# A change to a kernel

A Trainium2 kernel in Tile for eight cores. Each change is traced through the code before it is run; then its result is given, and at the end why.

## The inputs

From the reference program:

~~~python
D_MODEL = 1024
BATCH = 1
SEQ = 1024
DEPTH = 1
GRID_W = 64
CTX_LEN = 256
EPS = 1e-6
GLA_HEADS = 4
GLA_DK = D_MODEL // (2 * GLA_HEADS)
GLA_DV = D_MODEL // GLA_HEADS
GLA_WIDTH = GLA_HEADS * GLA_DV
GLA_RANK = 16
GLA_TAU = 16.0
GLA_CHUNK = 64
DIFF_DK = 64
DIFF_DV = 2 * DIFF_DK
DIFF_HEADS = D_MODEL // DIFF_DV
DIFF_WIDTH = DIFF_HEADS * DIFF_DV
Q_BLOCK = 128
ROPE_BASE = 10000.0
ROPE_AXIS_DIM = DIFF_DK // 2
IN_SIZES = (GLA_HEADS * GLA_DK, GLA_HEADS * GLA_DK, GLA_WIDTH, GLA_WIDTH, 2 * GLA_RANK,
            DIFF_HEADS * 2 * DIFF_DK, DIFF_HEADS * 2 * DIFF_DK, DIFF_WIDTH, DIFF_WIDTH,
            D_MODEL, D_MODEL)
IN_WIDTH = sum(IN_SIZES)
kernel_name = 'hybrid_gla_diffattn_gated_parallel_block'
_drawn_inputs = setup_float32
def setup_float32(seed: int = 0) -> dict:
    key = jax.random.key(0)
    ks = jax.random.split(key, 17)
    nrm = lambda k, shape, s: jax.random.normal(k, shape, jnp.float32) * s
    return {
        'x': nrm(ks[0], (BATCH, SEQ, D_MODEL), 1.0),
        'c': nrm(ks[1], (BATCH, D_MODEL), 1.0),
        'ctx': nrm(ks[2], (BATCH, CTX_LEN, D_MODEL), 1.0),
        'c_ctx': nrm(ks[3], (D_MODEL,), 1.0),
        'w_ada': nrm(ks[4], (DEPTH, D_MODEL, 3 * D_MODEL), D_MODEL ** -0.5),
        'b_ada': nrm(ks[5], (DEPTH, 3 * D_MODEL), 0.02),
        'w_in': nrm(ks[6], (DEPTH, D_MODEL, IN_WIDTH), D_MODEL ** -0.5),
        'gla_w_decay': nrm(ks[7], (DEPTH, 2, GLA_RANK, GLA_HEADS * GLA_DK), GLA_RANK ** -0.5),
        'gla_b_decay': nrm(ks[8], (DEPTH, 2, GLA_HEADS * GLA_DK), 0.1),
        'gla_norm': 1.0 + nrm(ks[9], (DEPTH, GLA_DV), 0.02),
        'diff_q_norm': 1.0 + nrm(ks[10], (DEPTH, DIFF_DK), 0.02),
        'diff_k_norm': 1.0 + nrm(ks[11], (DEPTH, DIFF_DK), 0.02),
        'diff_lambda': nrm(ks[12], (DEPTH, 4, DIFF_DK), 0.1),
        'diff_norm': 1.0 + nrm(ks[13], (DEPTH, DIFF_DV), 0.02),
        'w_br_gla': nrm(ks[14], (DEPTH, GLA_WIDTH, D_MODEL), GLA_WIDTH ** -0.5),
        'w_br_diff': nrm(ks[15], (DEPTH, DIFF_WIDTH, D_MODEL), DIFF_WIDTH ** -0.5),
        'w_out': nrm(ks[16], (DEPTH, D_MODEL, D_MODEL), D_MODEL ** -0.5),
    }
def setup_float32(seed=0):
    import zlib
    import numpy as np
    out = dict(_drawn_inputs(seed))
    spreads = {}
    factors = {'ctx': 2.682,
     'gla_b_decay': 4.365,
     'gla_norm': 8.0,
     'diff_q_norm': 8.0,
     'diff_k_norm': 8.0,
     'diff_lambda': 8.0,
     'diff_norm': 8.0}
    for name, (base, spread) in spreads.items():
        noise = np.random.default_rng([zlib.crc32(name.encode()), seed]).standard_normal(out[name].shape)
        drawn = base * np.exp(spread * noise) if base else spread * noise
        out[name] = __import__('jax').numpy.asarray(drawn.astype(out[name].dtype))
    for name, factor in factors.items():
        out[name] = (out[name] * factor).astype(out[name].dtype)
    return out
def setup_inputs():
    return {k: jnp.asarray(v).astype(jnp.bfloat16) for k, v in setup_float32(0).items()}
~~~

## The kernel

This version passes the check below. Lines that stand in the diff are not repeated here, as marked.

~~~python
import contextlib
import math
import numpy as np
import ml_dtypes
import concourse.bass as bass
import concourse.tile as tile
from concourse import mybir
BF = mybir.dt.bfloat16
F32 = mybir.dt.float32
F32R = mybir.dt.float32r
F16 = mybir.dt.float16
AF = mybir.ActivationFunctionType
ALU = mybir.AluOpType
AX = mybir.AxisListType
ALL = ("core_a", "core_b", "hbm")
GROUPS = [list(range(8))]
EPS = 1e-6
LAM_INIT = 0.8 - 0.6 * math.exp(0.0)
def input_shard_spec():
    return {
        "w_ada": (None, None, ALL),
        "b_ada": (None, ALL),
        "gla_w_decay": (None, None, None, ("core_a", "core_b")),
        "gla_b_decay": (None, None, ("core_a", "core_b")),
        "gla_norm": (None, "hbm"),
        "ctx": (None, ALL, None),
    }
def _constants():
    p = np.arange(128)
    ident = np.eye(128, dtype=np.float32)
    d = p % 64
    inv = 10000.0 ** (-np.arange(0, 32, 2, dtype=np.float64) / 32)
    t = np.arange(1024)
    ang = np.where((d < 32)[:, None], (t // 64)[None, :], (t % 64)[None, :]) * inv[d % 16][:, None]
    cos, sin = np.cos(ang), np.sin(ang)
    rot = np.zeros((128, 128), np.float32)
    for o in range(128):
        if o % 32 < 16:
            rot[o + 16, o] = -1.0
        else:
            rot[o - 16, o] = 1.0
    blk = ((p[:, None] // 64) == (p[None, :] // 64)) / 64.0
    j = p[:, None]
    i = p[None, :]
    trif = np.concatenate([(j <= i) * 1.0 - (j <= 63), (j <= 63) * 1.0, np.ones((128, 1))], 1) / 16
    trib = np.concatenate([(j >= i) * 1.0 - (j >= 64), (j >= 64) * 1.0, np.ones((128, 1))], 1) / 16
    mf = (j <= i) * 1.0
    mb = (j >= i) * 1.0
    ones = np.ones((128, 128))
    cb = np.concatenate([ident, rot, blk, trif, trib, ones, mf, mb], 1).astype(ml_dtypes.bfloat16)
    cf = np.concatenate([cos, sin], 1).astype(np.float32)
    return cb, cf
def kernel(tc, ins, outs):
    nc = tc.nc
    out = outs[0]
    cb_np, cf_np = _constants()
    cb_d = nc.inline_tensor(cb_np, name="cb_tab")
    cf_d = nc.inline_tensor(cf_np, name="cf_tab")
    NB = cb_np.shape[1]
    pid = nc.sync.partition_id()
    w_in = ins["w_in"]
    col = lambda n: ins[n][:, :].flatten().rearrange("(p o) -> p o", o=1)
    es = contextlib.ExitStack()
    with es:
        P = es.enter_context(tc.sbuf_pool(name="persist", bufs=1))
        W2 = es.enter_context(tc.sbuf_pool(name="work2", bufs=2))
# ... lines 67 to 75 stand in the diff
        bada = P.tile([128, 3], BF, name="bada")
        xown = P.tile([128, 1024], BF, name="xown")
        xctx = P.tile([32, 1024], BF, name="xctx", tag="tagL")
        nc.scalar.dma_start(out=cc[0:8, :], in_=ins["c"][:, :].flatten().rearrange("(k p) -> k p", p=128))
        nc.sync.dma_start(out=xown[:], in_=ins["x"][0, bass.ds(pid * 128, 128), :])
        nc.scalar.dma_start(out=cb[:, 0:128], in_=cb_d[:, 0:128])
        nc.sync.dma_start(out=xctx[:], in_=ins["ctx"][0, :, :])
        nc.scalar.dma_start(out=cc[8:16, :], in_=ins["c_ctx"][:].rearrange("(k p) -> k p", p=128))
        for hh in range(2):
            nc.sync.dma_start(out=wada[:, hh * 4:hh * 4 + 4, :], in_=ins["w_ada"][0, hh * 512:(hh + 1) * 512, :].rearrange("(k p) c -> p k c", p=128))
        nc.scalar.dma_start(out=bada[:], in_=ins["b_ada"][:, :].flatten().rearrange("(k p) -> p k", p=128))
        ident = cb[:, 0:128]
        blkm = cb[:, 256:384]
        trif = cb[:, 384:514]
        trib = cb[:, 514:644]
        ones = cb[:, 644:772]
        mskf = cb[:, 772:900]
        mskb = cb[:, 900:1028]
        cf = P.tile([128, 2048], F32, name="cf", tag="tagC")
        cosT, sinT = cf[:, 0:1024], cf[:, 1024:2048]
        bulk = []
        def bload(o, i):
            bulk.append(nc.sync.dma_start(out=o, in_=i))
        def wload(name, off, dyn=None, w=128):
            t = P.tile([128, 8, w], BF, name=name, tag=name)
            sl = slice(off, off + w) if dyn is None else bass.ds(dyn * 128 + off, w)
            bload(t[:], w_in[0, :, sl].rearrange("(k p) c -> p k c", p=128))
            return t
# ... lines 104 to 137 stand in the diff
        hraw = [P.tile([128, 8, 4, 160], F16, name=f"hraw{hh}", tag=f"tagA{hh}") for hh in range(2)]
        ssx = P.tile([128, 2], F32, name="ssx")
        nc.vector.memset(ssx[:], 1.0)
        sqa = W2.tile([128, 1024], BF, tag="t2k", name="sqa", bufs=5)
        sqb = W2.tile([128, 1024], BF, tag="t2k", name="sqb", bufs=5)
        nc.scalar.activation(out=sqa[:], in_=xown[:], func=AF.Square, accum_out=ssx[:, 0:1])
        nc.vector.tensor_tensor_reduce(out=sqb[0:32, :], in0=xctx[:], in1=xctx[:], scale=1.0, scalar=0.0, op0=ALU.mult, op1=ALU.add, accum_out=ssx[0:32, 1:2])
        nc.scalar.activation(out=ssx[:], in_=ssx[:], func=AF.Ln, scale=1.0 / 1024, bias=epsc[:, 0:1])
        nc.scalar.activation(out=ssx[:], in_=ssx[:], func=AF.Exp, scale=-0.5)
        dgx = P.tile([128, 128], F16, name="dgx")
        dgc = P.tile([32, 32], F16, name="dgc")
# ... lines 149 to 155 stand in the diff
                nc.tensor.matmul(px[:, o:o + 128], xown[:, k * 128:(k + 1) * 128], dgx[:], start=True, stop=True)
            for kk in range(4):
                k = hh * 4 + kk
# ... lines 159 to 172 stand in the diff
        nc.vector.tensor_copy(out=ccf[:], in_=ccT_ps[:])
        cce = P.tile([128, 16], F32, name="cce")
        nc.scalar.activation(out=cce[:], in_=ccf[:], func=AF.Exp, scale=-1.0)
        nc.vector.tensor_scalar(out=cce[:], in0=cce[:], scalar1=1.0, scalar2=None, op0=ALU.add)
        nc.vector.reciprocal(out=cce[:], in_=cce[:])
        sc = P.tile([128, 2, 8], BF, name="sc")
        nc.vector.tensor_tensor(out=sc[:].rearrange("p a b -> p (a b)"), in0=ccf[:], in1=cce[:], op=ALU.mult)
        mod_ps = bank(F32, (128, 3, 2))
        for jj in range(3):
            for k in range(8):
                nc.tensor.matmul(mod_ps[:, jj, :], wada[:, k, jj * 128:(jj + 1) * 128], sc[:, :, k], start=(k == 0), stop=(k == 7))
        badaf = P.tile([128, 3], F32, name="badaf")
        nc.vector.tensor_copy(out=badaf[:], in_=bada[:])
        mine = P.tile([128, 3, 2], F32, name="mine")
# ... lines 187 to 199 stand in the diff
        shf = P.tile([128, 8, 2], F32, name="shf")
        nc.vector.tensor_copy(out=shf[:], in_=modv[:, 0:8, :])
        hm = [P.tile([128, 8, 4, 128], F16, name=f"hm{hh}", tag=f"tagB{hh}") for hh in range(2)]
        hc = P.tile([128, 8, 256], F16, name="hc")
        for k in range(8):
            hr, ho = hraw[k // 4], hm[k // 4]
            kk = k % 4
            nc.vector.tensor_scalar(out=ho[:, :, kk, 0:128], in0=hr[:, :, kk, 0:128], scalar1=sc1[:, k, 0:1], scalar2=shf[:, k, 0:1], op0=ALU.mult, op1=ALU.add)
            nc.scalar.activation(out=hc[:, k, :].rearrange("p (a b) -> p a b", b=32), in_=hr[:, :, kk, 128:160], func=AF.Identity, scale=sc1[:, k, 1:2], bias=shf[:, k, 1:2])
        def hmov(k, c0, n):
            t = hm[k // 4]
            if c0 >= 1024:
                return hc[:, k, :]
            return t[:, c0 // 128:(c0 + n) // 128, k % 4, :]
        def hstat(k, i):
            t = hm[k // 4]
            if i >= 8:
                return hc[:, k, (i - 8) * 128:(i - 7) * 128]
            return t[:, i, k % 4, :]
# ... lines 219 to 225 stand in the diff
        nc.vector.tensor_scalar(out=gains[:, 2:3], in0=gains[:, 2:3], scalar1=0.5, scalar2=None, op0=ALU.mult)
        nc.vector.tensor_scalar(out=gains[:, 3:4], in0=gains[:, 3:4], scalar1=0.5 * (1.0 - LAM_INIT), scalar2=None, op0=ALU.mult)
        rotr = P.tile([128, 128], F32R, name="rotr")
        nc.vector.tensor_copy(out=rotr[:], in_=cb[:, 128:256])
        def projT(o, w, c0, n):
            for k in range(8):
                nc.tensor.matmul(o, w[:, k, :], hmov(k, c0, n), start=(k == 0), stop=(k == 7))
            return o
        qT = P.tile([128, 1024], F32R, name="qT")
        kT = P.tile([128, 1280], F32R, name="kT")
        rq = P.tile([128, 8, 2], F32, name="rq")
# ... lines 237 to 255 stand in the diff
        for c0, n in ((0, 512), (512, 512), (1024, 256)):
            sq = W2.tile([128, 512], BF, tag="qsq", name="qsq")[:, 0:n]
            nc.scalar.activation(out=sq, in_=kps[:, c0:c0 + n], func=AF.Square)
            ms = bank()[:, 0:n]
            nc.tensor.matmul(ms, blkm, sq, start=True, stop=True)
            nc.scalar.activation(out=rrk[:, c0:c0 + n], in_=ms, func=AF.Ln, bias=epsc[:, 0:1])
# ... lines 262 to 268 stand in the diff
        for c0 in (0, 512):
            sq = W2.tile([128, 512], BF, tag="qsq", name="qsq")
            nc.scalar.activation(out=sq[:], in_=qps[:, c0:c0 + 512], func=AF.Square)
            for s in range(4):
                nc.tensor.matmul(msq[:, c0 // 128 + s, :], sq[:, s * 128:(s + 1) * 128], cb[:, 256:384:64], start=True, stop=True)
# ... lines 274 to 279 stand in the diff
            for s in range(2):
                i = i2 * 2 + s
# ... lines 282 to 292 stand in the diff
            for s in range(2):
# ... lines 294 to 317 stand in the diff
        lsum = P.tile([128, 2], F32, name="lsum")
        nc.vector.tensor_reduce(out=lsum[:], in_=lprod[:], axis=AX.X, op=ALU.add)
        lexp = P.tile([128, 2], F32, name="lexp")
        nc.scalar.activation(out=lexp[:], in_=lsum[:], func=AF.Exp)
        nlam = P.tile([128, 1], F32, name="nlam")
        nc.vector.tensor_tensor(out=nlam[:], in0=lexp[:, 1:2], in1=lexp[:, 0:1], op=ALU.subtract)
        nc.vector.tensor_scalar(out=nlam[:], in0=nlam[:], scalar1=-LAM_INIT, scalar2=None, op0=ALU.add)
        qs = [P.tile([128, 8, 128], BF, name=f"qs{dd}") for dd in range(2)]
        ks = [P.tile([128, 10, 128], BF, name=f"ks{dd}", tag=f"ks{dd}") for dd in range(2)]
        kb = [P.tile([128, 10, 128], BF, name=f"kb{dd}", tag=f"kb{dd}") for dd in range(2)]
        kst = [P.tile([128, 10, 128], BF, name=f"kst{dd}", tag=("tagD", "tagE")[dd]) for dd in range(2)]
        Z = [P.tile([128, 8, 128], BF, name=f"Z{dd}") for dd in range(2)]
        St = [P.tile([128, 128], F32, name=f"St{dd}") for dd in range(2)]
        gT = [P.tile([128, 1024], BF, name=f"gT{n}") for n in range(2)]
        m_send = P.tile([128, 8, 256], BF, name="m_send", tag="Ep0")
        m_recv = P.tile([128, 8, 256], BF, name="m_recv", tag="tagM")
        a_send = P.tile([128, 8, 256], BF, name="a_send")
        a_recv = P.tile([128, 8, 256], BF, name="a_recv", tag="tagF")
        b_send = P.tile([128, 8, 128], BF, name="b_send", tag="En0")
        b_recv = P.tile([128, 8, 128], BF, name="b_recv", tag="En1")
        f2 = lambda t: t.rearrange("p a b -> p (a b)")
        f3 = lambda t: t.rearrange("p (a b) -> p a b", b=128)
        def a2a(dst, src):
            with tc.collective(replica_groups=GROUPS, shared_outs=[dst[:]], sems=1) as c:
                (rv,) = c.sems
                inc = c.remote_dma_broadcast_einops(dst[:], src[:], remote_sem=rv, rearrange="R p S c -> S p R c")
                c.wait_inc(rv, inc, acquire=[dst[:]])
        def gla_k():
            for c0, n in ((1024, 256), (0, 512), (512, 512)):
                ps = projT(bank()[:, 0:n], w_gk, c0, n)
                i0, i1 = c0 // 128, (c0 + n) // 128
                for dd in range(2):
                    nc.vector.tensor_tensor(out=f2(ks[dd][:, i0:i1, :]), in0=ps, in1=f2(En[dd][:, i0:i1, :]), op=ALU.mult)
                    bcol = 127 if dd == 0 else 0
                    for i in range(i0, i1):
                        nc.gpsimd.tensor_scalar(out=kb[dd][:, i, :], in0=ks[dd][:, i, :], scalar1=Ep[dd][:, i, bcol:bcol + 1], scalar2=None, op0=ALU.mult)
        def gla_q():
            for c0 in (0, 512):
                ps = projT(bank()[:], w_gq, c0, 512)
                i0, i1 = c0 // 128, c0 // 128 + 4
                for dd in range(2):
                    nc.vector.scalar_tensor_tensor(out=qs[dd][:, i0:i1, :], in0=f3(ps), scalar=128 ** -0.5, in1=Ep[dd][:, i0:i1, 0:128], op0=ALU.mult, op1=ALU.mult)
        def gla_kt():
            for lo, hi in ((8, 10), (0, 4), (4, 8)):
                for dd in range(2):
                    pt = bank(BF)
                    for i in range(lo, hi):
                        nc.tensor.transpose(pt[:, (i - lo) * 128:(i - lo + 1) * 128], kb[dd][:, i, :], ident)
                    nc.scalar.copy(out=f2(kst[dd][:, lo:hi, :]), in_=pt[:, 0:(hi - lo) * 128])
        orders = [[8, 9, 0, 1, 2, 3, 4, 5, 6, 7], [9, 8, 7, 6, 5, 4, 3, 2, 1, 0]]
        def gla_state(steps):
            for step in steps:
                u = bank(F32, (128, 2, 128)) if step < 9 else None
                for dd in range(2):
                    i = orders[dd][step]
                    if step >= 2:
                        nc.gpsimd.tensor_scalar(out=Z[dd][:, i, :], in0=St[dd][:], scalar1=Ep[dd][:, i, 128:129], scalar2=None, op0=ALU.mult)
                    if step == 9:
                        continue
                    nc.tensor.matmul(u[:, dd, :], kst[dd][:, i, :], V[:, i, 0:128], start=True, stop=True)
                    if step == 0:
                        nc.vector.tensor_copy(out=St[dd][:], in_=u[:, dd, :])
                    else:
                        nc.vector.scalar_tensor_tensor(out=St[dd][:], in0=St[dd][:], scalar=Ep[dd][:, i, 129:130], in1=u[:, dd, :], op0=ALU.mult, op1=ALU.add)
        def gate(w, n):
            for c0 in (0, 512):
                ps = projT(bank()[:], w, c0, 512)
                sg = W2.tile([128, 512], BF, tag="sg", name="sg")
                nc.scalar.activation(out=sg[:], in_=ps, func=AF.Tanh, scale=0.5)
                nc.vector.scalar_tensor_tensor(out=gT[n][:, c0:c0 + 512], in0=sg[:], scalar=1.0, in1=ps, op0=ALU.add, op1=ALU.mult)
        def mix(w, jj):
            for c0 in (0, 512):
                ps = projT(bank()[:], w, c0, 512)
                nc.scalar.activation(out=m_send[:, c0 // 128:c0 // 128 + 4, jj * 128:(jj + 1) * 128], in_=f3(ps), func=AF.Tanh, scale=0.5)
        sms = {}
        def gla_scores(g):
            for dd in range(2):
                sp = bank()
                for c4 in range(4):
                    i = g * 4 + c4
                    nc.tensor.matmul(sp[:, c4 * 128:(c4 + 1) * 128], ks[dd][:, i, :], qs[dd][:, i, :], start=True, stop=True)
                sm = W2.tile([128, 4, 128], BF, tag=f"sm{dd}", name="sm")
                msk = (mskf if dd == 0 else mskb).rearrange("p (o b) -> p o b", o=1).to_broadcast([128, 4, 128])
                nc.vector.tensor_tensor(out=sm[:], in0=f3(sp[:]), in1=msk, op=ALU.mult)
                sms[g, dd] = sm
        def gla_out(g):
            oT = bank()
            for c4 in range(4):
                i = g * 4 + c4
                o = oT[:, c4 * 128:(c4 + 1) * 128]
                nc.tensor.matmul(o, V[:, i, 0:128], sms[g, 0][:, c4, :], start=True, stop=False)
                nc.tensor.matmul(o, V[:, i, 0:128], sms[g, 1][:, c4, :], start=False, stop=False)
                nc.tensor.matmul(o, Z[0][:, i, :], qs[0][:, i, :], start=False, stop=False)
                nc.tensor.matmul(o, Z[1][:, i, :], qs[1][:, i, :], start=False, stop=True)
            sq = W2.tile([128, 512], BF, tag="qsq", name="gsq")
            nc.scalar.activation(out=sq[:], in_=oT[:], func=AF.Square)
            nc.vector.scalar_tensor_tensor(out=a_send[:, g * 4:g * 4 + 4, 0:128], in0=f3(oT[:]), scalar=gains[:, 2:3], in1=f3(gT[0][:, g * 512:(g + 1) * 512]), op0=ALU.mult, op1=ALU.mult)
            ssp = bank()
            nc.tensor.matmul(ssp[:], ones, sq[:], start=True, stop=True)
            nc.scalar.copy(out=a_send[:, g * 4:g * 4 + 4, 128:256], in_=f3(ssp[:]))
        osb = P.tile([128, 8, 128], BF, name="osb")
        oss = P.tile([128, 8], F32, name="oss")
        mhalf = P.tile([128, 4], F32, name="mhalf")
# ... lines 421 to 445 stand in the diff
            for gi, (lo, hi) in enumerate(((0, 4), (4, 8), (8, 10))):
                tp = bank()
                for kt in range(lo, hi):
                    o = tp[:, (kt - lo) * 128:(kt - lo + 1) * 128]
                    nc.tensor.matmul(o, Es[0][:, kt * 128:(kt + 1) * 128], Ds[0][:], start=True, stop=False)
                    nc.tensor.matmul(o, Es[1][:, kt * 128:(kt + 1) * 128], Ds[1][:], start=False, stop=True)
                (nc.vector.tensor_copy if gi == 1 else nc.scalar.copy)(out=f2(AT[:, lo:hi, :]), in_=tp[:, 0:(hi - lo) * 128])
            op = bank()
            for kt in range(10):
                nc.tensor.matmul(op[:, 0:128], AT[:, kt, :], V[:, kt, 128:256], start=(kt == 0), stop=(kt == 9))
            osq = W2.tile([128, 128], F32, tag="osq", name="osq")
            nc.scalar.activation(out=osq[:], in_=op[:, 0:128], func=AF.Square, accum_out=oss[:, qt:qt + 1])
            nc.vector.tensor_copy(out=osb[:, qt, :], in_=op[:, 0:128])
        def attn_out(g):
            ro = W2.tile([128, 4], F32, tag="ro", name="ro")
            nc.vector.tensor_scalar(out=ro[:], in0=oss[:, g * 4:g * 4 + 4], scalar1=1.0 / 128, scalar2=EPS, op0=ALU.mult, op1=ALU.add)
            nc.gpsimd.tensor_tensor(out=ro[:], in0=ro[:], in1=mhalf[:], op=ALU.pow)
            ot = bank()
            for s in range(4):
                dgo = W2.tile([128, 128], BF, tag="dgo", name="dgo", bufs=4)
                nc.vector.tensor_scalar(out=dgo[:], in0=ident, scalar1=ro[:, s:s + 1], scalar2=None, op0=ALU.mult)
                nc.tensor.matmul(ot[:, s * 128:(s + 1) * 128], osb[:, g * 4 + s, :], dgo[:], start=True, stop=True)
            nc.vector.scalar_tensor_tensor(out=f2(b_send[:, g * 4:g * 4 + 4, :]), in0=ot[:], scalar=gains[:, 3:4], in1=gT[1][:, g * 512:(g + 1) * 512], op0=ALU.mult, op1=ALU.mult)
        def fold_g():
            g_bc = P.tile([128, 1024], BF, name="g_bc", tag="tagL")
            for hh in range(2):
                gp = bank()
                for k in range(hh * 4, hh * 4 + 4):
                    gb = W2.tile([128, 128], BF, tag="gbr", name="gbr")
                    nc.vector.tensor_copy(out=gb[:], in_=modv[:, 16 + k, 0:1].to_broadcast([128, 128]))
# ... lines 476 to 505 stand in the diff
            t = P.tile([128, 1024], BF, name=f"wbd{k}", tag=tag)
            nc.sync.dma_start(out=t[:], in_=ins["w_br_diff"][0, k * 128:(k + 1) * 128, :])
            wbd.append(t)
        attn(7)
        attn_out(1)
        a2a(b_recv, b_send)
        ssum = P.tile([128, 4, 128], F32, name="ssum", tag="kb0")
        av = a_recv[:].rearrange("p (h two) c -> p h two c", two=2)
        nc.vector.tensor_tensor(out=ssum[:], in0=av[:, :, 0, 128:256], in1=av[:, :, 1, 128:256], op=ALU.add)
        nc.scalar.activation(out=ssum[:], in_=ssum[:], func=AF.Ln, scale=1.0 / 256, bias=epsc[:, 0:1])
        nc.scalar.activation(out=ssum[:], in_=ssum[:], func=AF.Exp, scale=-0.5)
        aT = P.tile([128, 4, 2, 128], BF, name="aT", tag="kb1")
        for hf in range(2):
            nc.vector.tensor_tensor(out=aT[:, :, hf, :], in0=av[:, :, hf, 0:128], in1=ssum[:], op=ALU.mult)
        aTv = aT[:].rearrange("p a b c -> p (a b) c")
# ... lines 521 to 527 stand in the diff
        for hh in range(2):
            sl = slice(hh * 4, hh * 4 + 4)
            nc.vector.scalar_tensor_tensor(out=ty[:, 0, sl, :], in0=m_recv[:, sl, 0:128], scalar=1.0, in1=f3(pg[:, hh * 512:(hh + 1) * 512]), op0=ALU.add, op1=ALU.mult)
        for ct in range(8):
            for k in range(8):
                nc.tensor.matmul(pd[:, ct * 128:(ct + 1) * 128], wbd[k][:, ct * 128:(ct + 1) * 128], b_recv[:, k, :], start=(k == 0), stop=(k == 7))
        for hh in range(2):
            sl = slice(hh * 4, hh * 4 + 4)
            nc.vector.scalar_tensor_tensor(out=ty[:, 1, sl, :], in0=m_recv[:, sl, 128:256], scalar=1.0, in1=f3(pd[:, hh * 512:(hh + 1) * 512]), op0=ALU.add, op1=ALU.mult)
            nc.vector.tensor_tensor(out=yT[:, sl, :], in0=ty[:, 0, sl, :], in1=ty[:, 1, sl, :], op=ALU.add)
        for hh in range(2):
            fo = bank()
            cs = slice(hh * 512, (hh + 1) * 512)
            nc.tensor.matmul(fo[:], ident, xown[:, cs], start=True, stop=False)
            for ct in range(8):
                nc.tensor.matmul(fo[:], yT[:, ct, :], wo[ct][:, cs], start=False, stop=(ct == 7))
            (nc.vector.tensor_copy if hh else nc.scalar.copy)(out=fin[:, cs], in_=fo[:])
        fa = [P.tile([128, 8, 512], BF, name=f"fin_all{hh}", tag=f"tagB{hh}") for hh in range(2)]
        ov = out[0, :, :].rearrange("(r p) f -> p r f", p=128)
        for hh in range(2):
            with tc.collective(replica_groups=GROUPS, shared_outs=[fa[hh][:]], sems=1) as c:
                (rv,) = c.sems
                inc = c.remote_dma_broadcast_einops(fa[hh][:], fin[:, hh * 512:(hh + 1) * 512], remote_sem=rv, repeat="R p f -> S p R f")
                c.wait_inc(rv, inc, acquire=[fa[hh][:]])
            (nc.sync if hh else nc.scalar).dma_start(out=ov[:, :, hh * 512:(hh + 1) * 512], in_=fa[hh][:])
~~~

## The check

Each version is built for the chip and then run in the instruction-level simulator with its race detector on. The run must end, and the outputs must be finite and agree with the reference within bounds. A version can fail by a data race, a semaphore race, a deadlock, NaN or inf, wrong values, a read of memory that it has not written, or a refusal by the build. The simulator fills memory that was never written with NaN and refuses most reads of bytes that still belong to an earlier tile. Tile gives a tile its slot at its first write; tiles of one tag take their slots in the order in which the code first writes them, while other ready work may be reordered; a deadlock over slots is found when the kernel is built.

## Change 1, to the kernel above

~~~diff
--- before.py
+++ after.py
@@ -67,9 +67,8 @@
         PS = es.enter_context(tc.psum_pool(name="ps", bufs=1))
         nc.scalar.preload_act_table_set("natural_log_exp_and_others")
         def bank(dt=F32, shape=(128, 512)):
-            return PS.tile(list(shape), dt, tag="mm", bufs=2, name="mm")
-        def big(dt=F32):
-            return PS.tile([128, 1536], dt, tag="S", bufs=2, name="S")
+            return PS.tile(list(shape), dt, tag="mm", bufs=3, name="mm")
+        SP = PS.tile([128, 2560], F32, name="SP")
         cb = P.tile([128, NB], BF, name="cb")
         cc = P.tile([16, 128], BF, name="cc")
         wada = P.tile([128, 8, 384], BF, name="wada", tag="tagD")
@@ -104,34 +103,36 @@
         gv_raw = P.tile([128, 4], BF, name="gv_raw")
         wdec = P.tile([33, 256], BF, name="wdec")
         lam_raw = P.tile([128, 256], BF, name="lam_raw")
-        nc.gpsimd.memset(wdec[:], 0.0)
+        nc.vector.memset(wdec[:], 0.0)
+        aload = lambda o, i: nc.scalar.dma_start(out=o, in_=i)
+        for r in range(2):
+            aload(gv_raw[r * 64:(r + 1) * 64, 0:1], col("diff_q_norm"))
+            aload(gv_raw[r * 64:(r + 1) * 64, 1:2], col("diff_k_norm"))
+        aload(cb[:, 128:NB], cb_d[:, 128:NB])
+        aload(gv_raw[:, 2:3], col("gla_norm"))
+        aload(gv_raw[:, 3:4], col("diff_norm"))
+        aload(lam_raw[:], ins["diff_lambda"][:, :, :].flatten().rearrange("(o c) -> o c", o=1).to_broadcast([128, 256]))
+        aload(wdec[0:16, 0:128], ins["gla_w_decay"][0, 0, :, :])
+        aload(wdec[16:32, 128:256], ins["gla_w_decay"][0, 1, :, :])
+        aload(wdec[32:33, :], ins["gla_b_decay"][0, :, :].flatten().rearrange("(o c) -> o c", o=1))
         w_dk = wload("w_dk", 4128, pid)
         w_dq = wload("w_dq", 3104, pid)
         nfree = len(bulk)
-        bload(cb[:, 128:NB], cb_d[:, 128:NB])
-        for r in range(2):
-            bload(gv_raw[r * 64:(r + 1) * 64, 0:1], col("diff_q_norm"))
-            bload(gv_raw[r * 64:(r + 1) * 64, 1:2], col("diff_k_norm"))
+        bload(cf[:], cf_d[:, :])
+        w_lr = wload("w_lr", 3072, None, 32)
         wv = P.tile([128, 8, 256], BF, name="wv", tag="tagM")
         bload(wv[:, :, 128:256], w_in[0, :, bass.ds(pid * 128 + 5152, 128)].rearrange("(k p) c -> p k c", p=128))
         bload(wv[:, :, 0:128], w_in[0, :, bass.ds(pid * 128 + 1024, 128)].rearrange("(k p) c -> p k c", p=128))
-        bload(cf[:], cf_d[:, :])
-        w_lr = wload("w_lr", 3072, None, 32)
-        bload(wdec[0:16, 0:128], ins["gla_w_decay"][0, 0, :, :])
-        bload(wdec[16:32, 128:256], ins["gla_w_decay"][0, 1, :, :])
-        bload(wdec[32:33, :], ins["gla_b_decay"][0, :, :].flatten().rearrange("(o c) -> o c", o=1))
         w_gk = wload("w_gk", 512, pid // 2)
         w_gq = wload("w_gq", 0, pid // 2)
-        bload(gv_raw[:, 2:3], col("gla_norm"))
-        bload(gv_raw[:, 3:4], col("diff_norm"))
-        bload(lam_raw[:], ins["diff_lambda"][:, :, :].flatten().rearrange("(o c) -> o c", o=1).to_broadcast([128, 256]))
         w_gg = wload("w_gg", 2048, pid)
         w_dg = wload("w_dg", 6176, pid)
         w_mg = wload("w_mg", 7200, pid)
         w_md = wload("w_md", 8224, pid)
         wbg = P.tile([128, 8, 1024], BF, name="wbg")
         bload(wbg[:], ins["w_br_gla"][0, :, :].rearrange("(k p) c -> p k c", p=128))
-        epsc = P.tile([128, 2], F32, name="epsc")
+        epsc = P.tile([128, 3], F32, name="epsc")
+        nc.vector.memset(epsc[:, 2:3], math.exp(-20.0))
         nc.vector.memset(epsc[:, 0:1], EPS)
         nc.vector.memset(epsc[:, 1:2], math.log(0.125))
         xs = [P.tile([128, 4, 160], F16, name=f"xs{hh}") for hh in range(2)]
@@ -149,7 +150,7 @@
         nc.vector.tensor_scalar(out=dgx[:], in0=ident, scalar1=ssx[:, 0:1], scalar2=None, op0=ALU.mult)
         nc.vector.tensor_scalar(out=dgc[:], in0=ident[0:32, 0:32], scalar1=ssx[0:32, 1:2], scalar2=None, op0=ALU.mult)
         for hh in range(2):
-            px = big()
+            px = SP[:, hh * 1024:(hh + 1) * 1024]
             for kk in range(4):
                 k = hh * 4 + kk
                 o = kk * 128
@@ -159,14 +160,6 @@
                 nc.tensor.matmul(px[:, 512 + kk * 32:512 + kk * 32 + 32], xctx[:, k * 128:(k + 1) * 128], dgc[:], start=True, stop=True)
             nc.vector.tensor_copy(out=xs[hh][:, :, 0:128], in_=px[:, 0:512].rearrange("p (a b) -> p a b", b=128))
             nc.scalar.copy(out=xs[hh][:, :, 128:160], in_=px[:, 512:640].rearrange("p (a b) -> p a b", b=32))
-        gathers = []
-        def gather(hh):
-            with tc.collective(replica_groups=GROUPS, shared_outs=[hraw[hh][:]], sems=1) as c:
-                (rv,) = c.sems
-                inc = c.remote_dma_broadcast_einops(hraw[hh][:].rearrange("p r k c -> p r (k c)"), xs[hh][:].rearrange("p k c -> p (k c)"), remote_sem=rv, repeat="R p f -> S p R f")
-                gathers.append(c.last_trigger)
-                c.wait_inc(rv, inc, acquire=[hraw[hh][:]])
-        gather(0)
         ccT_ps = bank(BF, (128, 16))
         nc.tensor.transpose(ccT_ps[:], cc[:], ident[0:16, 0:16])
         ccf = P.tile([128, 16], F32, name="ccf")
@@ -187,13 +180,18 @@
         mod = P.tile([128, 8, 6], F32, name="mod")
         for a in range(2):
             nc.vector.tensor_tensor(out=mine[:, :, a], in0=mod_ps[:, :, a], in1=badaf[:], op=ALU.add)
-        with tc.collective(replica_groups=GROUPS, shared_outs=[mod[:]], sems=1) as c:
-            (rv,) = c.sems
-            inc = c.remote_dma_broadcast_einops(mod[:], mine[:].rearrange("p a b -> p (a b)"), remote_sem=rv, repeat="R p f -> S p R f")
-            c.wait_inc(rv, inc, acquire=[mod[:]])
-        gather(1)
+        with tc.collective(replica_groups=GROUPS, shared_outs=[hraw[0][:], mod[:], hraw[1][:]], sems=3) as c:
+            gsem = lambda hh, rv: c.remote_dma_broadcast_einops(hraw[hh][:].rearrange("p r k c -> p r (k c)"), xs[hh][:].rearrange("p k c -> p (k c)"), remote_sem=rv, repeat="R p f -> S p R f")
+            i0 = gsem(0, c.sems[0])
+            gath = [c.last_trigger]
+            i1 = c.remote_dma_broadcast_einops(mod[:], mine[:].rearrange("p a b -> p (a b)"), remote_sem=c.sems[1], repeat="R p f -> S p R f")
+            i2 = gsem(1, c.sems[2])
+            gath.append(c.last_trigger)
+            c.wait_inc(c.sems[0], i0, acquire=[hraw[0][:]])
+            c.wait_inc(c.sems[1], i1, acquire=[mod[:]])
+            c.wait_inc(c.sems[2], i2, acquire=[hraw[1][:]])
         for b_ in bulk[nfree:]:
-            tc.add_manual_dep(b_.ins, gathers[-1].ins.name, mybir.DependencyInfo(mybir.DependencyClass.Sync, mybir.DependencyReason.DATA), reason="bulk after gather")
+            tc.add_manual_dep(b_.ins, gath[-1].ins.name, mybir.DependencyInfo(mybir.DependencyClass.Sync, mybir.DependencyReason.DATA), reason="bulk after gather")
         modv = mod[:].rearrange("p r (j a) -> p (r j) a", a=2)
         sc1 = P.tile([128, 8, 2], F32, name="sc1")
         nc.vector.tensor_scalar(out=sc1[:], in0=modv[:, 8:16, :], scalar1=1.0, scalar2=None, op0=ALU.add)
@@ -219,7 +217,8 @@
         wo = []
         for hh in range(2):
             t = P.tile([128, 4, 1024], BF, name=f"wo{hh}", tag=f"tagA{hh}")
-            nc.sync.dma_start(out=t[:], in_=ins["w_out"][0, hh * 512:(hh + 1) * 512, :].rearrange("(k p) c -> p k c", p=128))
+            wl = nc.sync.dma_start(out=t[:], in_=ins["w_out"][0, hh * 512:(hh + 1) * 512, :].rearrange("(k p) c -> p k c", p=128))
+            tc.add_manual_dep(wl.ins, bulk[-1].ins.name, mybir.DependencyInfo(mybir.DependencyClass.Sync, mybir.DependencyReason.DATA), reason="w_out last")
             wo += [t[:, kk, :] for kk in range(4)]
         gains = P.tile([128, 4], F32, name="gains")
         nc.vector.tensor_copy(out=gains[:], in_=gv_raw[:])
@@ -237,19 +236,18 @@
         def rope(ps, gcol, dst, rr):
             for c0 in (0, 512):
                 qg = W2.tile([128, 512], F32R, tag="t2k", name="qg", bufs=5)
-                nc.scalar.activation(out=qg[:], in_=ps[:, c0:c0 + 512], func=AF.Identity, scale=gains[:, gcol:gcol + 1])
+                if rr is None:
+                    nc.scalar.activation(out=qg[:], in_=ps[:, c0:c0 + 512], func=AF.Identity, scale=gains[:, gcol:gcol + 1])
+                else:
+                    nc.vector.scalar_tensor_tensor(out=qg[:], in0=ps[:, c0:c0 + 512], scalar=gains[:, gcol:gcol + 1], in1=rr[:, c0:c0 + 512], op0=ALU.mult, op1=ALU.mult)
                 rp = bank()
                 nc.tensor.matmul(rp[:], rotr[:], qg[:], start=True, stop=True)
                 t1 = W2.tile([128, 512], F32, tag="t2k", name="qt1", bufs=5)
                 nc.gpsimd.tensor_tensor(out=t1[:], in0=qg[:].bitcast(F32), in1=cosT[:, c0:c0 + 512], op=ALU.mult)
                 t2 = W2.tile([128, 512], F32, tag="t2k", name="qt2", bufs=5)
                 nc.vector.tensor_tensor(out=t2[:], in0=rp[:], in1=sinT[:, c0:c0 + 512], op=ALU.mult)
-                if rr is None:
-                    nc.vector.tensor_tensor(out=dst[:, c0:c0 + 512], in0=t1[:], in1=t2[:], op=ALU.add)
-                else:
-                    nc.gpsimd.tensor_tensor(out=t1[:], in0=t1[:], in1=t2[:], op=ALU.add)
-                    nc.vector.tensor_tensor(out=dst[:, c0:c0 + 512], in0=t1[:], in1=rr[:, c0:c0 + 512], op=ALU.mult)
-        kps = big()
+                nc.vector.tensor_tensor(out=dst[:, c0:c0 + 512], in0=t1[:], in1=t2[:], op=ALU.add)
+        kps = SP[:, 0:1280]
         for c0, n in ((0, 512), (512, 512), (1024, 256)):
             projT(kps[:, c0:c0 + n], w_dk, c0, n)
         rrk = P.tile([128, 1280], F32, name="rrk", tag="tagD")
@@ -262,7 +260,7 @@
             nc.scalar.activation(out=rrk[:, c0:c0 + n], in_=rrk[:, c0:c0 + n], func=AF.Exp, scale=-0.5)
         rope(kps, 1, kT, rrk)
         nc.vector.scalar_tensor_tensor(out=kT[:, 1024:1280], in0=kps[:, 1024:1280], scalar=gains[:, 1:2], in1=rrk[:, 1024:1280], op0=ALU.mult, op1=ALU.mult)
-        qps = big()
+        qps = SP[:, 1536:2560]
         for c0 in (0, 512):
             projT(qps[:, c0:c0 + 512], w_dq, c0, 512)
         msq = bank(F32, (128, 8, 2))
@@ -274,6 +272,11 @@
         nc.scalar.activation(out=rq[:], in_=msq[:], func=AF.Ln, bias=epsc[:, 0:1])
         nc.scalar.activation(out=rq[:], in_=rq[:], func=AF.Exp, scale=-0.5, bias=epsc[:, 1:2])
         rope(qps, 0, qT, None)
+        lrT = P.tile([33, 1280], BF, name="lrT", tag="tagL")
+        nc.vector.memset(lrT[32:33, :], 1.0)
+        for c0, n in ((0, 512), (512, 512), (1024, 256)):
+            ps = projT(bank()[0:32, 0:n], w_lr, c0, n)
+            nc.vector.tensor_copy(out=lrT[0:32, c0:c0 + n], in_=ps)
         V = P.tile([128, 10, 256], BF, name="V")
         for i2 in range(5):
             ps = bank()
@@ -282,11 +285,6 @@
                 for k in range(8):
                     nc.tensor.matmul(ps[:, s * 256:(s + 1) * 256], hstat(k, i), wv[:, k, :], start=(k == 0), stop=(k == 7))
             (nc.vector.tensor_copy if i2 % 2 else nc.scalar.copy)(out=V[:, i2 * 2:i2 * 2 + 2, :].rearrange("p a b -> p (a b)"), in_=ps[:])
-        lrT = P.tile([33, 1280], BF, name="lrT", tag="tagL")
-        nc.vector.memset(lrT[32:33, :], 1.0)
-        for c0, n in ((0, 512), (512, 512), (1024, 256)):
-            ps = projT(bank()[0:32, 0:n], w_lr, c0, n)
-            nc.vector.tensor_copy(out=lrT[0:32, c0:c0 + n], in_=ps)
         la = P.tile([128, 10, 256], BF, name="la", tag="tagF")
         for i2 in range(5):
             z = bank()
@@ -294,24 +292,23 @@
                 i = i2 * 2 + s
                 nc.tensor.matmul(z[:, s * 256:(s + 1) * 256], lrT[:, i * 128:(i + 1) * 128], wdec[:], start=True, stop=True)
             e = W2.tile([128, 512], F32, tag="t2k", name="lae", bufs=5)
-            zm = W2.tile([128, 512], F32, tag="t2k", name="zm", bufs=5)
-            nc.vector.tensor_scalar(out=zm[:], in0=z[:], scalar1=0.0, scalar2=None, op0=ALU.min)
-            nc.scalar.activation(out=e[:], in_=z[:], func=AF.Abs)
+            nc.vector.tensor_scalar(out=e[:], in0=z[:], scalar1=-20.0, scalar2=None, op0=ALU.max)
             nc.scalar.activation(out=e[:], in_=e[:], func=AF.Exp, scale=-1.0)
-            nc.scalar.activation(out=e[:], in_=e[:], func=AF.Ln, bias=1.0)
-            nc.vector.tensor_tensor(out=la[:, i2 * 2:i2 * 2 + 2, :].rearrange("p a b -> p (a b)"), in0=zm[:], in1=e[:], op=ALU.subtract)
+            nc.scalar.activation(out=e[:], in_=e[:], func=AF.Ln, scale=math.exp(-20.0), bias=epsc[:, 2:3])
+            nc.vector.scalar_tensor_tensor(out=la[:, i2 * 2:i2 * 2 + 2, :].rearrange("p a b -> p (a b)"), in0=z[:], scalar=-20.0, in1=e[:], op0=ALU.min, op1=ALU.subtract)
         Ep = [P.tile([128, 10, 130], F32, name=f"Ep{dd}", tag=f"Ep{dd}") for dd in range(2)]
         En = [P.tile([128, 10, 128], BF, name=f"En{dd}", tag=f"En{dd}") for dd in range(2)]
-        for dd in range(2):
-            tri = trif if dd == 0 else trib
-            for lo, hi in ((0, 3), (3, 6), (6, 8), (8, 10)):
-                ps = bank()
-                for i in range(lo, hi):
-                    o = (i - lo) * 130
-                    nc.tensor.matmul(ps[:, o:o + 130], la[:, i, dd * 128:(dd + 1) * 128], tri, start=True, stop=True)
-                v = ps[:, 0:(hi - lo) * 130].rearrange("p (a b) -> p a b", b=130)
-                nc.scalar.activation(out=Ep[dd][:, lo:hi, :], in_=v, func=AF.Exp)
-                nc.scalar.activation(out=En[dd][:, lo:hi, :], in_=v[:, :, 0:128], func=AF.Exp, scale=-1.0)
+        def decays():
+            for dd in range(2):
+                tri = trif if dd == 0 else trib
+                for lo, hi in ((0, 3), (3, 6), (6, 8), (8, 10)):
+                    ps = bank()
+                    for i in range(lo, hi):
+                        o = (i - lo) * 130
+                        nc.tensor.matmul(ps[:, o:o + 130], la[:, i, dd * 128:(dd + 1) * 128], tri, start=True, stop=True)
+                    v = ps[:, 0:(hi - lo) * 130].rearrange("p (a b) -> p a b", b=130)
+                    nc.scalar.activation(out=Ep[dd][:, lo:hi, :], in_=v, func=AF.Exp)
+                    nc.scalar.activation(out=En[dd][:, lo:hi, :], in_=v[:, :, 0:128], func=AF.Exp, scale=-1.0)
         lprod = P.tile([128, 2, 64], F32, name="lprod")
         lv = lam_raw[:].rearrange("p (a b d) -> p a b d", a=2, b=2)
         nc.vector.tensor_tensor(out=lprod[:], in0=lv[:, :, 0, :], in1=lv[:, :, 1, :], op=ALU.mult)
@@ -421,25 +418,25 @@
         nc.vector.memset(mhalf[:], -0.5)
         def attn(qt):
             Es, Ds = [], []
-            SS = [big(), big()]
-            for c0, n in ((0, 512), (512, 512), (1024, 256)):
-                for m in range(2):
+            SS = [SP[:, 0:1280], SP[:, 1280:2560]]
+            for pa, pb in (((0, 512), (0, 256)), ((512, 512), (256, 512)), ((1024, 256), (768, 512))):
+                for m, (c0, n) in ((0, pa), (1, pb)):
                     pr = slice(m * 64, (m + 1) * 64)
                     nc.tensor.matmul(SS[m][:, c0:c0 + n], qT[pr, qt * 128:(qt + 1) * 128], kT[pr, c0:c0 + n], start=True, stop=True)
             for m in range(2):
                 S = SS[m]
                 nmx = W2.tile([128, 1], F32, tag="nmx", name="nmx", bufs=4)
-                nc.vector.tensor_reduce(out=nmx[:], in_=S[:, 0:1280], axis=AX.X, op=ALU.max, negate=True)
+                nc.vector.tensor_reduce(out=nmx[:], in_=S, axis=AX.X, op=ALU.max, negate=True)
                 nc.vector.tensor_tensor(out=nmx[:], in0=nmx[:], in1=rq[:, qt, m:m + 1], op=ALU.mult)
                 E = W2.tile([128, 1280], BF, tag=f"E{m}", name="E", bufs=2)
                 dn = W2.tile([128, 1], F32, tag=f"dn{m}", name="dn", bufs=2)
-                nc.scalar.activation(out=E[:], in_=S[:, 0:1280], func=AF.Exp, scale=rq[:, qt, m:m + 1], bias=nmx[:], accum_out=dn[:])
+                nc.scalar.activation(out=E[:], in_=S, func=AF.Exp, scale=rq[:, qt, m:m + 1], bias=nmx[:], accum_out=dn[:])
                 nc.vector.reciprocal(out=dn[:], in_=dn[:])
                 D = W2.tile([128, 128], BF, tag=f"D{m}", name="D", bufs=2)
                 if m == 0:
-                    nc.gpsimd.tensor_scalar(out=D[:], in0=ident, scalar1=dn[:], scalar2=None, op0=ALU.mult)
+                    nc.vector.tensor_scalar(out=D[:], in0=ident, scalar1=dn[:], scalar2=None, op0=ALU.mult)
                 else:
-                    nc.gpsimd.tensor_scalar(out=D[:], in0=ident, scalar1=dn[:], scalar2=nlam[:], op0=ALU.mult, op1=ALU.mult)
+                    nc.vector.tensor_scalar(out=D[:], in0=ident, scalar1=dn[:], scalar2=nlam[:], op0=ALU.mult, op1=ALU.mult)
                 Es.append(E)
                 Ds.append(D)
             AT = W2.tile([128, 10, 128], BF, tag="AT", name="AT", bufs=2)
@@ -476,30 +473,31 @@
                     nc.tensor.matmul(gp[:, (k % 4) * 128:(k % 4 + 1) * 128], gb[:], ident, start=True, stop=True)
                 nc.scalar.activation(out=g_bc[:, hh * 512:(hh + 1) * 512], in_=gp[:], func=AF.Identity, scale=0.5)
             for k in range(8):
-                nc.gpsimd.tensor_tensor(out=wo[k], in0=wo[k], in1=g_bc[:], op=ALU.mult)
+                nc.vector.tensor_tensor(out=wo[k], in0=wo[k], in1=g_bc[:], op=ALU.mult)
+        attn(0)
+        decays()
         gla_k()
+        attn(1)
         gla_q()
-        fold_g()
-        attn(0)
         gla_kt()
         gla_scores(0)
         gla_state(range(0, 5))
-        attn(1)
+        attn(2)
         gate(w_gg, 0)
         gla_state(range(5, 10))
         gla_scores(1)
-        attn(2)
+        attn(3)
         gla_out(0)
         gla_out(1)
         a2a(a_recv, a_send)
-        attn(3)
         gate(w_dg, 1)
+        attn(4)
         attn_out(0)
-        attn(4)
         mix(w_mg, 0)
         attn(5)
         mix(w_md, 1)
         a2a(m_recv, m_send)
+        fold_g()
         attn(6)
         wbd = []
         for k, tag in enumerate(("w_dk", "w_dq", "w_gk", "w_gq", "w_gg", "w_dg", "w_mg", "w_md")):
@@ -521,7 +519,7 @@
         fin = P.tile([128, 1024], BF, name="fin", tag="ks1")
         ty = P.tile([128, 2, 8, 128], F32, name="ty", tag="tagC")
         yT = P.tile([128, 8, 128], BF, name="yT", tag="ks0")
-        pg, pd = big(), big()
+        pg, pd = SP[:, 0:1024], SP[:, 1024:2048]
         for ct in range(8):
             for k in range(8):
                 nc.tensor.matmul(pg[:, ct * 128:(ct + 1) * 128], wbg[:, k, ct * 128:(ct + 1) * 128], aTv[:, k, :], start=(k == 0), stop=(k == 7))
~~~

### Trace

1. Hunks in order.
   - PSUM: tag "mm" goes from 2 to 3 slots. `big()` (tag "S") becomes one tile `SP` [128, 2560] F32.
   - Small loads move to the scalar queue, and the `wdec` memset moves to DVE. `epsc` gains a third column.
   - `px` becomes slices of SP.
   - Three collectives become one with `sems=3`. `gathers` becomes `gath`.
   - The `w_out` loads get a dependency on `bulk[-1]`.
   - `rope` applies `rr` before the rotation. `kps` and `qps` become SP slices.
   - `lrT` moves ahead of `V`. The log-sigmoid is rewritten.
   - The Ep/En loop becomes `decays()`.
   - `attn` uses two 1280-column halves of SP with new cuts. The D tiles are built on DVE.
   - `fold_g` multiplies on DVE and is called later. The main order changes. `pg, pd` become SP slices.

2. PSUM space. Three mm slots take 3 × 2048 = 6144 B, and SP takes 2560 × 4 = 10240 B. The sum is 16384 B, exactly the 16 KiB of a partition. SP covers five whole banks: columns 0, 512, 1024, 1536 and 2048 start banks 0 to 4. It fits with nothing left over.

3. Matmul outputs against bank edges.
   - `px` for hh=0 writes 0:512 and 512:640. For hh=1 it writes 1024:1536 and 1536:1664.
   - `kps` pieces are 0:512, 512:1024 and 1024:1280. `qps` pieces are 1536:2048 and 2048:2560.
   - `pg` and `pd` use 128-column pieces from 0 and 1024.
   - In `attn`, m=0 writes 0:512, 512:1024 and 1024:1280. For m=1, base 1280, `(0, 256)` gives 1280:1536, `(256, 512)` gives 1536:2048 and `(768, 512)` gives 2048:2560.

   No output crosses a bank, and each half covers 0..1280 without a gap. kT slices use the same c0, so the last is 768:1280, inside kT.

4. Bank 2 is now shared by the S0 tail and the S1 head. Does DVE reading S1 collide with ACT reading S0? `tensor_reduce` for m=1 reads banks 2 to 4 while the Exp for m=0 reads banks 0 to 2. Both are slices of the one tile SP, and Tile serializes same-bank pairs of different engines within a tensor. The same covers the next attn's matmuls against the Exp. The cost is time only.

5. Do `start=True` flags in bank 2 harm data? As the Trainium skill's PSUM page says, first_mm clears bits and not data. Every score matmul is a complete group (start and stop), so no later add depends on a cleared bit.

6. Row tiles: m=0 uses partitions 0:64 of qT and kT, m=1 uses 64:128. Both write bank 2, and the PSUM page warns that writes from different row tiles to one bank × quadrant collide if simultaneous. Tile gives only queue order here.
   - Code order is A0 (bank 0), B0 (rows 64, bank 2, 256 columns), A1 (rows 0, bank 1, 512 columns), B1 (rows 64, bank 3), A2 (rows 0, bank 2), B2 (bank 4).
   - The TensorE page says matmuls start and end in program order. A2 shares rows with A1, so it streams after A1. A1 starts no earlier than B0 and is 512 columns long against 256, so B0's stream is over.
   - If A0 and A1 are issued early, because banks 0 and 1 free first, the remaining order is B0, B1, A2. B1 uses the same rows as B0 and starts after it has streamed, and A2 starts after B1.

   In both orders a same-row matmul separates the two bank-2 writes. This is not a semaphore, so a stricter detector could object, but no overlap is shown.

7. Stale reads of SP: qps occupies banks 3 and 4, kps banks 0 to 2. attn(0) overwrites both only after rope's readers, which are accesses to the same tile. `px[:, 0:640]` is written in full by four 128s and four 32s before the copies.

8. The moved small loads: `wdec` is memset on DVE, then three DMAs write rows 0:16, 16:32 and 32:33. These overlap in the tile, so Tile orders them. `cb[:, 128:NB]` is loaded before the first use of `blkm`. All of `gv_raw` and `lam_raw` keeps a writer. `nfree = len(bulk)` is taken after w_dk and w_dq, and the later bulk entries still wait on `gath[-1]`.

9. The merged collective sends xs[0], mine and xs[1]. All are written earlier: the px loop is complete, and `mine` is filled just above. Each output has its own semaphore: `c.sems[0]` with i0, `[1]` with i1, `[2]` with i2. No wait can be met by another transfer's increment. `gath` receives the trigger of xs[1] last. Nothing inside waits on something gated by `gath`, since wada, bada, xown and the c loads are outside `bulk[nfree:]`. Is there a cycle? w_out waits on bulk[-1] = wbg, which waits on the trigger; hraw is released by the hm/hc writers, which do not need w_out. No cycle.

10. `rope` with rr: `qg = ps * gain * rr`. rrk comes from the 64-block mean `blkm`, so it is constant over each 64 partitions. The rotation moves within 32, so scaling commutes with it. One PSUM input (ps) and one SBUF input (rr) is legal for DVE. cos and sin are applied after, and dst is their sum, as before.

11. Log-sigmoid: e = max(z, -20), then exp(-e) ≤ e^20 ≈ 4.9e8. Ln(e^-20·e + e^-20) = ln(1 + exp(-max(z, -20))) - 20.
    - la = min(z, -20) minus that. For z = 3, min gives -20, so at first sight the result is off by 20; but subtracting (0.0486 - 20) gives -0.0486, which is right.
    - For z = -30: -30 - (20 - 20) = -30, right.
    - Does the cancellation cost accuracy? The fp32 step near 20 is about 2e-6, far under the rounding of the BF la, and the sums are divided by 16.
    - The bias `epsc[:, 2:3]` is written by the memset, and Ln's argument never reaches zero.

12. Slots by first-write order.
    - tagL: xctx, lrT, g_bc (fold_g now late, lrT read by the la loop).
    - Ep0: Ep[0] in `decays()`, then m_send in `mix(w_mg, 0)`, after gla_state(5..10).
    - En0: En[0], read in gla_k, then b_send in attn_out(0).
    - tagF: la, read in decays, then a_recv.
    - tagA: hraw then wo.

    Each old tile's last reader is written before the new tile's first write. `zm` leaves t2k, which only loosens it.

13. Main order: `decays()` precedes gla_k. attn(0) needs qT, kT, rq, V, nlam and `mhalf`-free code, all before. attn_out(0) follows attn(4), so osb and oss 0..3 are written, and gate(w_dg, 1) precedes it. gla_out follows gla_state(5..10) and both gla_scores calls. wbd reuses w_mg and w_md after both mixes. fold_g precedes the final wo matmuls.

14. D on DVE: `ident` BF, with dn and nlam as [128,1] F32 scalars of one dtype. Legal. All callers of `big` are replaced.

15. Forecast: no fault is found. The riskiest new access is bank 2 written by both row tiles. It is closed by the loop line `for m, (c0, n) in ((0, pa), (1, pb))`, whose order puts a same-row matmul between the two writes, together with the TensorE page's in-order rule. A race report there is the leading alternative, and a pass is expected.

Verdict before the run: it passes the check (chance of passing: 77 in 100).

### Result

The version failed with a data race.

~~~text
concourse.bass_interp.WorkerRaceCondition: Worker process crashed during simulation: 1 (exit code 1), 3 (exit code 1), 4 (exit code 1), 5 (exit code 1), 6 (exit code 1), 7 (exit code 1), 8 (exit code 1)
Worker 1 raised bass_rust.PsumBankConflict: PSUM bank conflict (core 0): PE WRITE(SP_106) and the earlier PE WRITE(SP_106) both use PSUM bank 2, partitions 0-31, and nothing orders them: the earlier instruction is PE instruction #410 and engine PE is only synchronized with PE instructions through #396. PSUM collision: two Tensor Engine matmuls from different row tiles (stationary operands at SBUF partitions 64 and 0, tiling mode 64x128) write the same PSUM bank quadrant (partitions 0-127 and 0-127) without ordering. The PE array runs different row tiles of one tiling mode concurrently; on trn2 [cut]
Prior Instruction I-600 :  PE Matmult out=[dt.float32@SP_106_set+1280:[[2560, 128], [1, 256]]] in=[dt.float32r@kT_285_set+81920:[[1280, 64], [1, 256]], dt.float32r@qT_284_set+65536:[[1024, 64], [1, 128]]] start_tensor_calc=True stop_tensor_calc=True tile_size=(64, 128) tile_position=(64, 0)  layer=timed_kernel
Current Instruction I-603 :  PE Matmult out=[dt.float32@SP_106_set+1024:[[2560, 128], [1, 256]]] in=[dt.float32r@kT_285_set+1024:[[1280, 64], [1, 256]], dt.float32r@qT_284_set:[[1024, 64], [1, 128]]] start_tensor_calc=True stop_tensor_calc=True tile_size=(64, 128) tile_position=(0, 0)  layer=timed_kernel
Prior Instruction Traceback:
File "kernel.py", line 477, in kernel
attn(0)
File "kernel.py", line 425, in attn
nc.tensor.matmul(SS[m][:, c0:c0 + n], qT[pr, qt * 128:(qt + 1) * 128], kT[pr, c0:c0 + n], start=True, stop=True)
~~~

## Trying a fix

Step 6 found these two writes and called queue order enough. I-600 is its B0: SP columns 1280:1536, rows at 64. I-603 is its A2: columns 1024:1280, rows at 0. Both write bank 2. The current instruction is synchronized with PE only through #396, while the earlier one is #410. This repair puts a waited event between them.

~~~diff
--- before.py
+++ after.py
@@ -420,12 +420,15 @@
             Es, Ds = [], []
             SS = [SP[:, 0:1280], SP[:, 1280:2560]]
-            for pa, pb in (((0, 512), (0, 256)), ((512, 512), (256, 512)), ((1024, 256), (768, 512))):
-                for m, (c0, n) in ((0, pa), (1, pb)):
-                    pr = slice(m * 64, (m + 1) * 64)
+            nms = []
+            for m, cuts in ((0, ((0, 512), (512, 512), (1024, 256))), (1, ((256, 512), (768, 512), (0, 256)))):
+                pr = slice(m * 64, (m + 1) * 64)
+                for c0, n in cuts:
                     nc.tensor.matmul(SS[m][:, c0:c0 + n], qT[pr, qt * 128:(qt + 1) * 128], kT[pr, c0:c0 + n], start=True, stop=True)
+                nmx = W2.tile([128, 1], F32, tag="nmx", name="nmx", bufs=4)
+                nc.vector.tensor_reduce(out=nmx[:], in_=SS[m], axis=AX.X, op=ALU.max, negate=True)
+                nms.append(nmx)
             for m in range(2):
                 S = SS[m]
-                nmx = W2.tile([128, 1], F32, tag="nmx", name="nmx", bufs=4)
-                nc.vector.tensor_reduce(out=nmx[:], in_=S, axis=AX.X, op=ALU.max, negate=True)
+                nmx = nms[m]
                 nc.vector.tensor_tensor(out=nmx[:], in0=nmx[:], in1=rq[:, qt, m:m + 1], op=ALU.mult)
                 E = W2.tile([128, 1280], BF, tag=f"E{m}", name="E", bufs=2)
~~~

The m=0 reduce reads bank 2 after its matmul and before the m=1 matmul into that bank. Tile serializes engines per bank within SP, so PE waits for DVE, and DVE has waited for the m=0 write. The next attn writes bank 2 only after both Exp reads. Values, the 16384 B of PSUM and two nmx tiles of four per call stay. The risk is that the edge is tracked by columns, or that a later fault was hidden. Chance of passing: 80 in 100.

The patched version passed the check.

The run confirms that the patched version builds and that no race is left in the check; it was not run on a chip. It cures the fault: the m=0 maximum sits between the two row tiles' writes to bank 2, and Tile's bank edges make PE wait for it. It gives up the alternating issue of the two halves. The wait spans the whole 1280-column reduction, more than the two writes alone need. `attn` is the one place to mend.

## Why change 1 failed

The deciding rule is on the Trainium skill's PSUM page: matmuls of different row tiles may not access one bank at the same time, and software must synchronize them. Before the change each half had its own 1536-column, three-bank tile, so the two row tiles never met in a bank. The skill page measured the collision on trn2 as error 1004 or silently wrong sums when such writes overlap. Whether these two overlap, with matmuls of the same row tile issued between them, was not run, so harm to a chip is unclear.

The trace in hindsight. Step 6 found the pair and dismissed it: "In both orders a same-row matmul separates the two bank-2 writes." It took a matmul on the same rows as ordering, drawn from program-order start and completion, though it admitted "This is not a semaphore". Its streaming estimate could suggest no overlap on the chip but could not meet the rule that software synchronizes row tiles. The printed cuts `(0, 256)` and `(1024, 256)`, with `pr` alternating 0:64 and 64:128, showed the violation. Step 15 repeated the error by naming the loop order as the closing line.

Steps 2 and 3 hold, and they already place both writes in bank 2. Step 4 holds too: its rule orders different engines on a bank of one tile, which the patched version uses by putting a DVE read between two PE writes.

To carry over. When a change packs PSUM regions so that they share a bank, list the row tile (operand start partition) and the output quadrants of each matmul that writes the bank; writes from two different row tiles of one tiling mode to the same bank and 32-partition quadrant need a real wait or an explicit drain between them, and issue order or an intervening matmul does not count as one.
